# A change to a kernel

A Trainium2 kernel in raw Bass. Each change is traced through the code before it is run; then its result is given, and at the end why.

## The inputs

From the reference program:

~~~python
D_MODEL = 2048
BATCH = 1
SEQ = 1024
DEPTH = 1
CTX_LEN = 256
GRID_W = 64
MIX_WIDTH = D_MODEL
POOL_WIDTH = MIX_WIDTH // 2
SSM_WIDTH = MIX_WIDTH - POOL_WIDTH
POOL_WINDOWS = (2, 4, 8, 16)
POOL_GROUPS = len(POOL_WINDOWS)
POOL_GROUP_W = POOL_WIDTH // POOL_GROUPS
SSM_GROUP_CH = 16
SSM_GROUPS = SSM_WIDTH // SSM_GROUP_CH
SSM_STATE = 64
DT_MIN = 1e-3
DT_MAX = 1e-1
EPS = 1e-6
kernel_name = "hybrid_pool_s5_prefix_dit_block"
_drawn_inputs = setup_inputs
def setup_inputs(seed: int = 0) -> dict:
    key = jax.random.key(seed)
    k = jax.random.split(key, 24)
    nrm = jax.random.normal
    D, G, N, H = D_MODEL, SSM_GROUPS, SSM_STATE, SSM_GROUP_CH
    n_idx = jnp.arange(N, dtype=jnp.float32)
    return {
        "x": nrm(k[0], (BATCH, SEQ, D), jnp.float32),
        "c": nrm(k[1], (BATCH, D), jnp.float32),
        "ctx": nrm(k[2], (BATCH, CTX_LEN, D), jnp.float32),
        "c_ctx": nrm(k[3], (D,), jnp.float32),
        "ada_w": nrm(k[4], (DEPTH, D, 3 * D), jnp.float32) * (0.5 * D ** -0.5),
        "ada_b": 0.01 * nrm(k[5], (DEPTH, 3 * D), jnp.float32),
        "norm_g": 1.0 + 0.01 * nrm(k[6], (DEPTH, D), jnp.float32),
        "in_w": nrm(k[7], (DEPTH, D, 2 * MIX_WIDTH), jnp.float32) * D ** -0.5,
        "pool_w": nrm(k[8], (DEPTH, POOL_GROUPS, POOL_GROUP_W, POOL_GROUP_W), jnp.float32) * POOL_GROUP_W ** -0.5,
        "pool_scale": 1.0 + 0.1 * nrm(k[9], (DEPTH, POOL_WIDTH), jnp.float32),
        "s5_lam_re": -0.5 + 0.01 * nrm(k[10], (DEPTH, 2, G, N), jnp.float32),
        "s5_lam_im": jnp.pi * n_idx + 0.01 * nrm(k[11], (DEPTH, 2, G, N), jnp.float32),
        "s5_log_dt": jax.random.uniform(k[12], (DEPTH, 2, G), jnp.float32,
                                        minval=math.log(DT_MIN), maxval=math.log(DT_MAX)),
        "s5_b_re": nrm(k[13], (DEPTH, 2, G, N, H), jnp.float32) * (2 * H) ** -0.5,
        "s5_b_im": nrm(k[14], (DEPTH, 2, G, N, H), jnp.float32) * (2 * H) ** -0.5,
        "s5_c_re": nrm(k[15], (DEPTH, 2, G, H, N), jnp.float32) * N ** -0.5,
        "s5_c_im": nrm(k[16], (DEPTH, 2, G, H, N), jnp.float32) * N ** -0.5,
        "s5_d": nrm(k[17], (DEPTH, SSM_WIDTH), jnp.float32),
        "glu_w": nrm(k[18], (DEPTH, SSM_WIDTH, 2 * SSM_WIDTH), jnp.float32) * SSM_WIDTH ** -0.5,
        "glu_b": 0.01 * nrm(k[19], (DEPTH, 2 * SSM_WIDTH), jnp.float32),
        "out_w": nrm(k[20], (DEPTH, MIX_WIDTH, D), jnp.float32) * MIX_WIDTH ** -0.5,
        "final_g": 1.0 + 0.01 * nrm(k[21], (D,), jnp.float32),
    }
def setup_inputs(seed=0):
    import zlib
    import numpy as np
    out = dict(_drawn_inputs(seed))
    spreads = {}
    factors = {'ctx': 64.0,
     'c_ctx': 64.0,
     'ada_b': 8.0,
     'norm_g': 31.402,
     'pool_scale': 4.068,
     's5_lam_re': 64.0,
     's5_lam_im': 54.392,
     's5_log_dt': 64.0,
     's5_b_re': 64.0,
     's5_b_im': 64.0,
     's5_c_re': 64.0,
     's5_c_im': 64.0,
     'glu_b': 64.0,
     'final_g': 29.898}
    for name, (base, spread) in spreads.items():
        noise = np.random.default_rng([zlib.crc32(name.encode()), seed]).standard_normal(out[name].shape)
        drawn = base * np.exp(spread * noise) if base else spread * noise
        out[name] = __import__('jax').numpy.asarray(drawn.astype(out[name].dtype))
    for name, factor in factors.items():
        out[name] = (out[name] * factor).astype(out[name].dtype)
    return out
~~~

## The kernel

This version passes the check below. Parts that the changes do not touch are left out, as marked.

~~~python
import math
from contextlib import ExitStack
import numpy as np
import concourse.bass as bass
from concourse import mybir
D = 2048
T = 1024
TC = 256
GW = 64
GR = T // GW
PW = D // 2
SW = D // 2
WINDOWS = (2, 4, 8, 16)
PGW = PW // len(WINDOWS)
SG, SH, SN = 64, 16, 64
KT = D // 128
L = 8
CX, CC = T // L, TC // L
SEQC = CX + CC
XC = SEQC + CC
GQ = 4
NQ = SG // GQ
EPS = 1e-6
NB = 512
LANES = 2 * L - 1
JP = L + 2
V_C, V_CC, V_ADAB, V_NG, V_GLUB, V_PS, V_END = 0, 16, 32, 80, 96, 112, 120
def hybrid_block(nc, x, c, ctx_in, c_ctx, ada_w, ada_b, norm_g, in_w, pool_w, pool_scale,
# ... lines 29 to 31 left out
    ALU = mybir.AluOpType
    ACT = mybir.ActivationFunctionType
    ds = bass.ds
    es = ExitStack()
    with es:
        def sem(name):
            return es.enter_context(nc.semaphore(name))
        def scratch(name, shape):
            kind = "ExternalOutput" if debug else "Internal"
            return nc.dram_tensor(name, shape, f32, kind=kind).ap()
# ... lines 42 to 44 left out
        up_scr = scratch("up_scr", [PW, T])
        pb_scr = scratch("pb_scr", [PW, T])
        yo_scr = scratch("yo_scr", [T, D])
        p_scr = scratch("p_scr", [NQ, 2, L, 2, GQ, SN])
        b_scr = scratch("b_scr", [NQ, 2, SH, 2, GQ, SN])
        ctab = scratch("ctab", [128, SG, 3, SH])
        qtab = scratch("qtab", [128, SG, 2, JP])
        btab = scratch("btab", [128, SG, 2, SH])
        BASE = 16512
        HI, LO, RAW = BASE, BASE + 65536, BASE + 131072
        WHI, WLO = RAW + 8192, RAW + 16384
        SMALL = RAW + 24576
        WK = SMALL + 2528
        def at(name, shape, offset, dt=f32):
            return nc.alloc_sbuf_tensor_at(name, shape, dt, offset=offset)
# ... lines 60 to 65 left out
        def small(name, shape, dt=f32):
            t = at(name, shape, o[0], dt)
            o[0] += (4 * int(np.prod(shape[1:])) + 31) // 32 * 32
            assert o[0] <= WK
            return t
# ... lines 71 to 94 left out
        SA, SB = HI + 49152, RAW
# ... lines 96 to 114 left out
        WORK_BYTES = 46464
# ... lines 116 to 118 left out
        def work(name, shape):
            t = at(name, shape, w_[0])
            w_[0] += 4 * int(np.prod(shape[1:]))
            assert w_[0] <= WK + WORK_BYTES
            return t
        X = work("X", [128, GQ, XC])
        PT = work("PT", [128, 2, GQ * SN])
        BT = work("BT", [128, 2, GQ * SN])
        H = work("H", [128, GQ, 2, CX])
        M = work("M", [128, GQ, L * SH])
        CQ = work("CQ", [128, GQ, 3, SH])
        QQ = work("QQ", [128, GQ, 2, JP])
        BZ = work("BZ", [128, 2, GQ, 2, SH])
        E = work("E", [128, 2, 2, GQ * SN])
        TG = work("TG", [128, 2, 256])
        F = work("F", [128, GQ, 2, JP, SH])
        yst = at("yst", [128, GQ, CX], w_[0])
        strip = work("strip", [SH, GQ, LANES, SH])
        R = work("R", [128, GQ, 2, SEQC])
        TV = work("TV", [128, 2, GQ * JP * SH])
        G = work("G", [128, GQ, 2, SEQC])
        y_in = [at(f"y_in{s}", [128, T], WK + (3072, 15424)[s]) for s in range(2)]
        gate_buf = [at(f"gate_buf{s}", [128, D], HI + 32768 + 8192 * s) for s in range(4)]
        sg = at("sg", [128, T], WK + 12288)
        z_in = at("z_in", [128, T], WK + 4096)
        bf = at("bf", [128, T], WK)
        zp_in = [at(f"zp_in{s}", [128, T], WK + (8192, 45056)[s]) for s in range(2)]
        up_in = [at(f"up_in{s}", [128, 2, T], (WK + 16384, LO + 57344)[s]) for s in range(2)]
        inv_in = at("inv_in", [128, T], WK + 24576)
        PA = at("PA", [128, 2048], WK + 28672)
        PB = at("PB", [128, 2048], WK + 36864)
# ... lines 150 to 159 left out
        S = {}
        def sm(name):
            if name not in S:
                S[name] = es.enter_context(nc.semaphore(name))
            return S[name]
        START = {"bank_free0": 1, "bank_free1": 1, "strip_evicted": 1, "s_read": 1, "y_evicted": 1, "pool_evicted": 1,
                 "zst_stored0": 16, "zst_stored1": 16, "zst_stored2": 16, "zst_stored3": 16, "y_done": 1, "yst_stored": 16, "hs_ready": 1,
                 "s_done": 1, "y_ready": 1, "y_added": 1, "skipped": 1}
        def past(name, n):
            return sm(name), n + START[name]
        ps = es.enter_context(nc.psum_tensor("ps", [128, 8, NB], f32))
        block = es.enter_context(nc.Block())
        PROJ = 12
        T_SSM, T_Z, T_POOL, T_GLU, T_OUT, T_END = 0, 16, 48, 64, 80, 112
        G_SSM, G_Z, G_POOL, G_GLU = 0, 4, 12, 16
        OUT_ORDER = (4, 5, 6, 0, 1, 2, 3, 7)
# ... lines 176 to 182 left out
        def _(sp):
# ... lines 184 to 187 left out
            def apart(semaphore, value):
                sp.wait_ge(semaphore, value)
                sp.sem_inc(sm("sp_passed"), 1)
            def ada_load(k, piece, s, buf=ada_buf):
                sp.dma_start(buf[s][:, :].unsqueeze(1), ada_rows[:, ds(k, 1), piece * D:(piece + 1) * D]) \
                    .then_inc(sm(f"ada_loaded{s}"), 16)
            for s in range(4):
                ada_load(s // 2, s % 2, s)
            with sp.Fori(1, 8) as i:
                for s in range(4):
                    apart(sm("ada_used"), i * 4 + (s - 3))
                    ada_load(i * 2 + s // 2, s % 2, s)
            def raw_free(t):
                apart(sm("w_lo_ready"), t - 1)
            def in_tile(col, a, s):
                sp.dma_start(w_raw[s][:, :].rearrange("p (b n) -> p b n", b=4),
                             in_tiles[:, a, :, ds(col, 256)]).then_inc(sm(f"w_loaded{s}"), 16)
            for j in range(4):
# ... lines 206 to 209 left out
                in_tile(PW, j, j % 2)
            with sp.Fori(1, 4) as i:
                for j in range(4):
                    raw_free(i * 4 + (T_SSM + j))
                    in_tile(i * 256 + PW, j, j % 2)
            def proj_tile(i, j):
                raw_free(i * PROJ + (T_Z + j))
                i_, part = i + j // PROJ, j % PROJ // 4
                in_tile(*(((i_ * 512 + (D + 256 * part)),) if part < 2 else (i_ * 256,)), j % 4, j % 2)
# ... lines 219 to 221 left out
            def load_u(q):
                for g in range(GQ):
                    sp.dma_start(X[:, g, :], u_q[ds(q, 1), :, :, g, :].rearrange("o t h c -> (o t) h c")).then_inc(sm("xq_loaded"), 16)
            def load_powers(q, d_):
                sp.dma_start(PT[:, :, :].rearrange("p a b -> p (a b)"),
                             p_q[ds(q, 1), d_, :, :].rearrange("o t f -> (o t) f").unsqueeze(1).broadcast_to([L, SH, 2 * GQ * SN])) \
                    .then_inc(sm("ptab_loaded"), 16)
                sp.dma_start(BT[:, :, :].rearrange("p a b -> p (a b)"),
                             b_q[ds(q, 1), d_, :, :].broadcast_to([L, SH, 2 * GQ * SN])) \
                    .then_inc(sm("ptab_loaded"), 16)
            def load_c(q):
                sp.dma_start(CQ[:, :, :, :], ctab[:, ds(q * GQ, GQ), :, :]).then_inc(sm("cq_loaded"), 16)
                sp.dma_start(QQ[:, :, :, :], qtab[:, ds(q * GQ, GQ), :, :]).then_inc(sm("cq_loaded"), 16)
            def load_b(q):
                for d_ in range(2):
                    rows = slice(64 * d_, 64 * d_ + 64)
                    sp.dma_start(BZ[rows, d_, :, :, :], btab[rows, ds(q * GQ, GQ), :, :]).then_inc(sm("bz_loaded"), 16)
            y_q = y_scr.rearrange("(q g h) t c -> q t h g c", g=GQ, h=SH)
            def lay_taps(q):
                for t_ in range(L):
                    sp.dma_start(M[SH * t_:SH * (t_ + 1), :, :],
                                 strip[:, :, L - 1 - t_:2 * L - 1 - t_, :].rearrange("p g a b -> p g (a b)")).then_inc(sm("m_loaded"), 16)
            def store_y(q):
                for g in range(GQ):
                    sp.dma_start(y_q[ds(q, 1), :, :, g, :].rearrange("o t h c -> (o t) h c"), yst[:, g, :]) \
                        .then_inc(sm("yst_stored"), 16)
            sp.sem_inc(sm("yst_stored"), START["yst_stored"])
            for j in range(3):
                proj_tile(0, j)
# ... lines 251 to 260 left out
            def proj_block(i, last):
                for j in range(PROJ):
# ... lines 263 to 270 left out
                    elif j == 9:
                        glu_tile_pair(0)
                    if last and j == PROJ - 1:
                        sp.wait_ge(sm("w_used"), T_GLU - 1)
                        for s in range(2):
                            ada_load(s, 2, s, gate_buf)
                        sp.wait_ge(sm("e_ready"), 2 * NQ)
                        sp.wait_ge(*past("s_done", NQ))
                        for k in range(2):
                            sp.dma_start(y_in[k][:, :], y_scr.rearrange("(k p) t c -> k p (t c)", p=128)[k]).then_inc(sm(f"y_loaded{k}"), 16)
                    if r == 0 and more:
                        apart(sm("e_ready"), q * 2 + 2)
                        load_powers(q + 1, 0)
                    if r == 1 and more:
                        apart(sm("e_ready"), q * 2 + 3)
                        load_powers(q + 1, 1)
                        apart(sm("f_ready"), q + 1)
                        load_c(q + 1)
                    if r == 2:
                        if more:
                            load_b(q + 1)
                            apart(*past("skipped", q + 1))
                            load_u(q + 1)
                        if last and a == 3:
                            sp.wait_ge(sm("w_used"), T_GLU)
                            for n in (2, 3):
                                ada_load(n, 2, n, gate_buf)
                        apart(*past("y_evicted", q + 1))
                        store_y(q)
            def glu_tile_pair(i):
                for h, col in enumerate((SW, 0)):
                    raw_free(i * 2 + (T_GLU + h))
                    sp.dma_start(w_raw[h][:, :].rearrange("p (b n) -> p b n", b=8),
                                 glu_tiles[:, :, ds(i * 128 + col, 128)]).then_inc(sm(f"w_loaded{h}"), 16)
            with sp.Fori(0, 3) as i:
                proj_block(i, False)
            proj_block(3, True)
            y_rows = y_scr.rearrange("(k p) t c -> k p (t c)", p=128)
            def load_y(k):
                sp.dma_start(y_in[k % 2][:, :], y_rows[k]).then_inc(sm(f"y_loaded{k % 2}"), 16)
            sp.wait_ge(*past("yst_stored", NQ * 64))
            for k in range(2, 8):
                sp.wait_ge(*past("y_ready", k - 1))
                load_y(k)
                sp.wait_ge(sm("ada_used"), 32 + k - 1)
                ada_load(k + 2, 2, (k + 2) % 4, gate_buf)
            for n in range(10, 16):
                sp.wait_ge(sm("ada_used"), 32 + n - 3)
                ada_load(n, 2, n % 4, gate_buf)
            with sp.Fori(1, 8) as i:
                glu_tile_pair(i)
            with sp.Fori(0, 4) as i:
                for j, a in enumerate(OUT_ORDER):
                    raw_free(i * 8 + (T_OUT + j))
                    sp.dma_start(w_raw[j % 2][:, :].rearrange("p (b n) -> p b n", b=2),
                                 out_tiles[:, a, :, ds(i * NB, NB)]).then_inc(sm(f"w_loaded{j % 2}"), 16)
            for tok in range(8):
                sp.wait_ge(sm("out_a_ready" if tok % 2 == 0 else "out_v_ready"), tok // 2 + 1)
                sp.dma_start(out[0, 128 * tok:128 * (tok + 1), 0:3 * NB], yfin[tok // 4][:, tok % 4, :]).then_inc(sm("stored"), 16)
                sp.wait_ge(sm("out_b_ready"), tok + 1)
                sp.dma_start(out[0, 128 * tok:128 * (tok + 1), 3 * NB:], yb[:, tok, :]).then_inc(sm("stored"), 16)
            sp.wait_ge(sm("stored"), 16 * 16)
        @block.tensor
        def _(pe):
            pe.sem_inc(sm("y_done"), START["y_done"])
            pe.sem_inc(sm("s_done"), START["s_done"])
            def x_transposes(i, s):
                pe.wait_ge(sm("xn_ready"), i + 1)
                for kb in range(4):
                    b = kb % 2
                    n = 2 * i + kb // 2
                    if n > 0:
                        pe.wait_ge(sm(f"tr_evicted{b}"), n)
                    for r in range(4):
                        k = 4 * kb + r
                        mm = pe.transpose(ps[:, 2 + b, 128 * r:128 * (r + 1)], x_tile[s][:, 128 * k:128 * (k + 1)], ident[:, :])
                    mm.then_inc(sm(f"tr_done{b}"), 1)
            def ada_matmuls(n, k, piece, s, first, last):
                pe.wait_ge(sm(f"ada_loaded{s}"), 16 * (n // 4 + 1))
                for q in range(4):
                    mm = pe.matmul(ps[32 * q:32 * q + 2, piece, :], cs[:, k, :], ada_buf[s][:, NB * q:NB * (q + 1)],
                                   start=first, stop=last)
                mm.then_inc(sm("ada_used"), 1)
            pe.wait_ge(sm("ident_ready"), 2)
            pe.wait_ge(sm("vecs_loaded"), 16 * len(vec_src))
# ... lines 356 to 401 left out
            def three(bank, cols, w, a, start, stop):
                (wh, wl), (ah, al) = w, a
                pe.matmul(ps[:, bank, 0:cols], wh, ah, start=start, stop=False)
                pe.matmul(ps[:, bank, 0:cols], wh, al, start=False, stop=False)
                return pe.matmul(ps[:, bank, 0:cols], wl, ah, start=False, stop=stop)
            def in_tile(t, s, j, g, ctx):
# ... lines 408 to 426 left out
                mm.then_inc(sm("w_used"), 1)
            with pe.Fori(0, 4) as i:
                for j in range(4):
                    in_tile(i * 4 + (T_SSM + j), j % 2, j, i + G_SSM, True)
            def ssm_states(q):
                pe.wait_ge(sm("xq_loaded"), q * 64 + 64)
                pe.wait_ge(sm("e_ready"), q * 2 + 2)
                pe.wait_ge(*past("strip_evicted", q))
                pe.wait_ge(*past("skipped", q))
                for g in range(GQ):
                    for ri in range(2):
                        for d_, rhs in ((0, X[:, g, 0:SEQC]), (1, X[:, g, XC - 1:CC - 1:-1])):
                            mm = pe.matmul(ps[64 * d_:64 * d_ + 64, 4 + g, ri * SEQC:(ri + 1) * SEQC],
                                           E[:, d_, ri, SN * g:SN * (g + 1)], rhs, start=True, stop=True)
                mm.then_inc(sm("s_done"), 1)
            def ssm_strips(q):
                pe.wait_ge(sm("f_ready"), q + 1)
                pe.wait_ge(sm("bz_loaded"), q * 32 + 32)
                pe.wait_ge(*past("s_read", q + 1))
                for g in range(GQ):
                    o_ = LANES * SH * (g % 2)
                    for d_, lo_, j0 in ((1, 0, 2), (0, (L - 1) * SH, 0)):
                        for ri in range(2):
                            mm = pe.matmul(ps[0:SH, 4 + g // 2, o_ + lo_:o_ + lo_ + L * SH], BZ[:, d_, g, ri, :],
                                           F[:, g, ri, j0:j0 + L, :].rearrange("p j h -> p (j h)"),
                                           start=(d_ == 1 and ri == 0), stop=(d_ == 0 and ri == 1), skip_group_check=True)
                mm.then_inc(sm("strip_done"), 1)
            def ssm_readout(q):
                pe.wait_ge(sm("m_loaded"), q * 128 + 128)
                pe.wait_ge(*past("hs_ready", q + 1))
                for g in range(GQ):
                    o_ = ps[:, 6, CX * g:CX * (g + 1)]
                    pe.matmul(o_, M[:, g, :], X[:, g, CC:CC + CX], start=True, stop=False)
                    pe.matmul(o_, F[:, g, 0, 1:L + 1, :].rearrange("p j h -> p (j h)"), H[:, g, 0, :], start=False, stop=False)
                    mm = pe.matmul(o_, F[:, g, 1, 1:L + 1, :].rearrange("p j h -> p (j h)"), H[:, g, 1, :], start=False, stop=True)
                mm.then_inc(sm("y_done"), 1)
            pe.wait_ge(*past("bank_free1", G_Z))
            with pe.Fori(0, 4) as i:
                for j in range(PROJ):
                    in_tile(i * PROJ + (T_Z + j), j % 2, j % 4, i * 3 + (G_Z + j // 4), False)
                    (ssm_states, ssm_strips, ssm_readout)[j % 3](i * 4 + j // 3)
            def pool_matmuls(g):
                up = up_in[(g + 1) % 2]
                pe.wait_ge(sm("diff_ready"), g * 2 + 2)
                pe.wait_ge(sm("pw_loaded"), g * 16 + 16)
                pe.wait_ge(*past("pool_evicted", g))
                for mo in range(2):
                    for n in range(2):
                        for k in range(2):
                            mm = pe.matmul(ps[:, 4 + 2 * mo + n, :], pw_in[:, k, 128 * mo:128 * (mo + 1)],
                                           up[:, k, NB * n:NB * (n + 1)], start=k == 0, stop=k == 1)
                    mm.then_inc(sm("pool_done"), 1)
            def gate_matmuls(n):
                pe.wait_ge(sm(f"ada_loaded{n % 4}"), 16 * (8 + n // 4 + 1))
                for q in range(4):
                    mm = pe.matmul(ps[32 * q:32 * q + 1, 7, :], cs[:, n, 0:1], gate_buf[n % 4][:, NB * q:NB * (q + 1)],
                                   start=n == 0, stop=n == 15)
                mm.then_inc(sm("ada_used"), 1)
            def glu_group(i, first=False):
                for h in range(2):
                    pe.wait_ge(sm("w_lo_ready"), i * 2 + (T_GLU + h + 1))
                    pe.wait_ge(*past(f"bank_free{1 - h}", i + G_GLU))
                    for k in range(8):
                        if first and h == 0:
                            pe.wait_ge(*past("y_ready", k + 1))
                        w = (w_hi[h][:, 128 * k:128 * (k + 1)], w_lo[h][:, 128 * k:128 * (k + 1)])
                        for n in range(2):
                            a = (act_hi[:, k, NB * n:NB * (n + 1)], act_lo[:, k, NB * n:NB * (n + 1)])
                            mm = three(2 * (1 - h) + n, NB, w, a, k == 0, k == 7)
                        if k == 7:
                            mm.then_inc(sm("w_used"), 1)
                        if first:
                            gate_matmuls(8 * h + k)
            pe.wait_ge(*past("s_read", NQ))
            glu_group(0, True)
            pe.wait_ge(*past("skipped", NQ))
            pe.wait_ge(sm("gate_row_ready"), 1)
            pool_matmuls(0)
            glu_group(1)
            pool_matmuls(1)
            for g, first, end in ((2, 2, 5), (3, 5, 7)):
                with pe.Fori(first, end) as i:
                    glu_group(i)
                pool_matmuls(g)
            glu_group(7)
            pe.wait_ge(*past("pool_evicted", 4))
            pe.wait_ge(sm("ones_ready"), 1)
            for q in range(4):
                mm = pe.matmul(ps[:, 4 + q, :], ones[32 * q:32 * q + 1, :], gate_row[32 * q:32 * q + 1, :], start=True, stop=True)
            mm.then_inc(sm("gate_done"), 1)
            with pe.Fori(0, 4) as i:
                for j, a_ in enumerate(OUT_ORDER):
                    pe.wait_ge(sm("w_lo_ready"), i * 8 + (T_OUT + j + 1))
# ... lines 520 to 540 left out
        def _(act):
# ... lines 542 to 547 left out
            def split_hi(t, s, n_loaded):
                act.wait_ge(sm(f"w_loaded{s}"), n_loaded)
                if not isinstance(t, int) or t >= 2:
                    act.wait_ge(sm("w_used"), t - 1)
                act.activation(w_hi[s][:, :], w_raw[s][:, :], ACT.Copy).then_inc(sm("w_hi_ready"), 1)
            def tiles(base, per, i, js):
                for j in js:
                    t = (i * per + (base + j))
                    split_hi(t, (base + j) % 2, i * (16 * per // 2) + 16 * ((base + j) // 2 + 1))
# ... lines 557 to 559 left out
            def x_norm(i, s, n_sq, n_ld):
                act.wait_ge(sm(f"xt_loaded{s}"), n_ld)
                for h in range(4):
                    if not isinstance(n_sq, int) or n_sq > 0 or h > 0:
                        act.wait_ge(sm("sq_chain"), n_sq + h)
                    act.activation(sq_junk[:, :], x_tile[s][:, NB * h:NB * (h + 1)], ACT.Square,
                                   accum_out=ssq[:, s, h:h + 1]).then_inc(sm("sq_chain"), 1)
            def x_evict(i, dst, col):
                for kb in (0, 2):
                    act.wait_ge(sm("tr_done0"), 2 * i + kb // 2 + 1)
                    act.activation(dst[:, 4 * kb:4 * kb + 4, ds(col, 128)],
                                   ps[:, 2, :].rearrange("p (r n) -> p r n", r=4), ACT.Copy).then_inc(sm("tr_evicted0"), 1)
            for s in range(2):
                x_norm(s, s, 4 * s, 16)
            for s in range(2):
                x_evict(s, cT, 128 * s)
                x_norm(2 + s, s, 8 + 4 * s, 32)
            with act.Fori(0, 3) as i:
                for s in range(2):
                    x_evict(i * 2 + (2 + s), xT, i * 256 + 128 * s)
# ... lines 580 to 612 left out
            act.dma_start(ctab, c_st[:, :, :, :]).then_inc(sm("params_stored"), 16)
            act.wait_ge(sm("ada_used"), 32)
            for q in range(4):
                e_ = act.activation(ada_row[32 * q:32 * q + 2, :, :], ps[32 * q:32 * q + 2, 0:2, :], ACT.Copy)
            e_.then_inc(sm("ada_row_ready"), 1)
            def h_split(ks):
                with act.Fori(*ks) as k:
                    act.wait_ge(sm("h_scaled"), k + 1)
                    act.activation(act_hi[:, ds(k, 1), :], xT[:, ds(k, 1), :], ACT.Copy).then_inc(sm("h_hi_ready"), 1)
# ... lines 622 to 650 left out
            u_evict(0)
            with act.Fori(1, 4) as i:
                tiles(T_SSM, 4, i, (1, 2, 3, 4))
                u_evict(i)
# ... lines 655 to 672 left out
            def taps(q):
                act.wait_ge(sm("strip_done"), q + 1)
                act.wait_ge(*past("yst_stored", q * 64))
                act.activation(strip[:, :, :, :].rearrange("p (b g) a c -> p b (g a c)", b=2),
                               ps[0:SH, 4:6, 0:2 * LANES * SH], ACT.Copy).then_inc(sm("strip_evicted"), 1)
            def readout(q):
                act.wait_ge(*past("skipped", q + 1))
                act.activation(yst[:, :, :].rearrange("p g c -> p (g c)"), yst[:, :, :].rearrange("p g c -> p (g c)"),
                               ACT.Gelu_apprx_tanh).then_inc(sm("y_evicted"), 1)
            with act.Fori(0, 4) as i:
                for j in range(PROJ):
                    q = i * 4 + j // 3
# ... lines 685 to 691 left out
            act.wait_ge(sm("w_used"), T_GLU)
            with act.Fori(0, 4) as i:
                for s in range(2):
                    act.wait_ge(sm(f"y_loaded{s}"), i * 16 + 16)
                    act.activation(act_hi[:, ds(i * 2 + s, 1), :], y_in[s][:, :].unsqueeze(1), ACT.Copy).then_inc(sm("y_hi_ready"), 1)
            def load_z(i):
                act.dma_start(z_in[:, :], z_scr.rearrange("(k p) t -> k p t", p=128)[ds(i + 8, 1), :, :].rearrange("o p t -> (o p) t")) \
                    .then_inc(sm("zb_loaded"), 16)
            def glu_group(i):
                tiles(T_GLU, 2, i, (1,))
                act.wait_ge(sm("w_used"), i * 2 + (T_GLU + 1))
                if not isinstance(i, int) or i > 0:
                    act.wait_ge(sm("bf_ready"), i)
                for n in range(2):
                    act.activation(sg[:, NB * n:NB * (n + 1)], ps[:, 2 + n, :], ACT.Sigmoid,
                                   bias=b2col[:, ds(i, 1)]).then_inc(sm("sg_ready"), 1)
                act.wait_ge(sm("sg_ready"), i * 2 + 2)
                act.sem_inc(sm("bank_free1"), 1)
                tiles(T_GLU, 2, i, (2,))
            def branch_hi(i, more):
                act.wait_ge(sm("bf_ready"), i + 1)
                act.activation(act_hi[:, ds(i + 8, 1), :], bf[:, :].unsqueeze(1), ACT.Copy).then_inc(sm("br_hi_ready"), 1)
                if more:
                    load_z(i + 1)
# ... lines 716 to 720 left out
            branch_hi(0, True)
            with act.Fori(1, 7) as i:
                glu_group(i)
                branch_hi(i, True)
# ... lines 725 to 735 left out
            def square_sums(i, n_):
                for tok in range(8):
                    act.wait_ge(*past("y_added", i * 8 + tok + 1))
                    if not isinstance(n_, int) or n_ + tok > 0:
                        act.wait_ge(sm("ysq_chain"), n_ + tok)
                    act.activation(sq_junk2[:, :], yb[:, tok, :], ACT.Square, accum_out=ysq[:, tok, ds(i, 1)]) \
                        .then_inc(sm("ysq_chain"), 1)
            tiles(T_OUT, 8, 0, range(2, 9))
            square_sums(0, 0)
            with act.Fori(1, 3) as i:
                tiles(T_OUT, 8, i, range(1, 9))
                square_sums(i, i * 8)
# ... lines 748 to 754 left out
        def _(dve):
            dve.sem_inc(sm("s_read"), START["s_read"])
            dve.sem_inc(sm("pool_evicted"), START["pool_evicted"])
            dve.sem_inc(sm("hs_ready"), START["hs_ready"])
            dve.sem_inc(sm("y_ready"), START["y_ready"])
# ... lines 760 to 762 left out
            def link(ins):
                chained[0] += 1
                ins.then_inc(sm("dve_chain"), 1)
                dve.wait_ge(sm("dve_chain"), chained[1] + chained[0])
            class repeat:
                def __init__(self, lo, hi, per):
                    self.lo, self.hi, self.per, self.f = lo, hi, per, dve.Fori(lo, hi)
                def __enter__(self):
                    i = self.f.__enter__()
                    self.base = chained[0]
                    chained[1] = i * self.per
                    chained[0] -= self.per * self.lo
                    return i
                def __exit__(self, *a):
                    chained[0] += self.per * self.lo
                    assert chained[0] - self.base == self.per, chained[0] - self.base
                    chained[0], chained[1] = self.base + self.per * (self.hi - self.lo), 0
                    return self.f.__exit__(*a)
            TT, TS, STT = dve.tensor_tensor, dve.tensor_scalar, dve.scalar_tensor_tensor
            def rsqrt(r, v, tmp):
                link(TS(r.bitcast(i32), v.bitcast(i32), -0.5, 1597463007.0, ALU.mult, ALU.add))
                for _ in range(3):
                    link(STT(tmp, r, v, r, ALU.mult, ALU.mult))
                    link(TS(tmp, tmp, -0.5, 1.5, ALU.mult, ALU.add))
                    link(TT(r, r, tmp, ALU.mult))
# ... lines 788 to 795 left out
            def x_scale(i, s):
                dve.wait_ge(sm("sq_chain"), i * 4 + 4)
                link(dve.tensor_reduce(rs[:, 0:1], ssq[:, s, :], mybir.AxisListType.X, ALU.add))
                link(TS(rs[:, 1:2], rs[:, 0:1], 1.0 / D, EPS, ALU.mult, ALU.add))
                rsqrt(rs[:, 2:3], rs[:, 1:2], rs[:, 3:4])
                TS(x_tile[s][:, :], x_tile[s][:, :], rs[:, 2:3], None, ALU.mult).then_inc(sm("xn_ready"), 1)
            def x_evict(i, dst, col):
                for kb in (1, 3):
                    dve.wait_ge(sm("tr_done1"), 2 * i + kb // 2 + 1)
                    dve.tensor_copy(dst[:, 4 * kb:4 * kb + 4, ds(col, 128)],
                                    ps[:, 3, :].rearrange("p (r n) -> p r n", r=4)).then_inc(sm("tr_evicted1"), 1)
            for s in range(2):
                x_scale(s, s)
                x_evict(s, cT, 128 * s)
            with repeat(1, 5, 2 * 12) as i:
                for s in range(2):
                    x_scale(i * 2 + s, s)
                    x_evict(i * 2 + s, xT, i * 256 + (128 * s - 256))
            P = {n_: t[:, :] for n_, t in pp.items()}
            def exp(dst, x_, n_, r_, p_, bits):
                MAGIC = 12582912.0
                link(TS(r_, x_, -88.0, 89.0, ALU.max, ALU.min))
                link(TS(n_, r_, 1.0 / math.log(2.0), MAGIC, ALU.mult, ALU.add))
                link(TS(n_, n_, MAGIC, None, ALU.subtract))
                link(STT(r_, n_, -0.693359375, r_, ALU.mult, ALU.add))
                link(STT(r_, n_, 2.12194440e-4, r_, ALU.mult, ALU.add))
                link(TS(p_, r_, 1.0 / 5040, None, ALU.mult))
                for k in (720, 120, 24, 6, 2, 1):
                    link(STT(p_, p_, 1.0 / k, r_, ALU.add, ALU.mult))
                link(TS(bits, n_, 127.0, 8388608.0, ALU.add, ALU.mult))
                link(STT(dst, p_, 1.0, bits.bitcast(f32), ALU.add, ALU.mult))
            def reduce_angle(dst, x_, n_):
                MAGIC = 12582912.0
                link(TS(n_, x_, 1.0 / (2 * math.pi), MAGIC, ALU.mult, ALU.add))
                link(TS(n_, n_, MAGIC, None, ALU.subtract))
                c1 = 6.28125
                c2 = float(np.float32(np.floor((2 * math.pi - c1) * 2 ** 21) / 2 ** 21))
                c3 = 2 * math.pi - c1 - c2
                link(STT(dst, n_, -c1, x_, ALU.mult, ALU.add))
                link(STT(dst, n_, -c2, dst, ALU.mult, ALU.add))
                link(STT(dst, n_, -c3, dst, ALU.mult, ALU.add))
                return TS(dst, dst, -math.pi, math.pi, ALU.max, ALU.min)
# ... lines 838 to 923 left out
            def split_lo(t, s):
                dve.wait_ge(sm("w_hi_ready"), t + 1)
                TT(w_lo[s][:, :], w_raw[s][:, :], w_hi[s][:, :].bitcast(f32), ALU.subtract).then_inc(sm("w_lo_ready"), 1)
            def tiles(base, per, i, js):
                for j in js:
                    split_lo(i * per + (base + j), (base + j) % 2)
            def h_split(lo_, hi_):
                with dve.Fori(lo_, hi_) as k:
                    TS(xT[:, ds(k, 1), :], xT[:, ds(k, 1), :], gmul[:, ds(k, 1), 0], modT[:, 0, ds(k, 1), 0],
                       ALU.mult, ALU.add).then_inc(sm("h_scaled"), 1)
                    dve.wait_ge(sm("h_hi_ready"), k + 1)
                    TT(act_lo[:, ds(k, 1), :], xT[:, ds(k, 1), :], act_hi[:, ds(k, 1), :].bitcast(f32), ALU.subtract) \
                        .then_inc(sm("h_ready"), 1)
# ... lines 937 to 951 left out
            dve.sem_inc(sm("tabs_free"), 1)
            with dve.Fori(1, 4) as i:
                tiles(T_SSM, 4, i, (1, 2, 3, 4))
            dve.wait_ge(sm("w_used"), T_Z)
# ... lines 956 to 963 left out
                def cb(e):
                    return CQ[:, :, e:e + 1, :].broadcast_to([128, GQ, JP, SH])
                def qb(ri):
                    return QQ[:, :, ri, :].unsqueeze(3).broadcast_to([128, GQ, JP, SH])
# ... lines 968 to 1002 left out
            def skip(q):
                dve.wait_ge(*past("y_done", q + 1))
                dve.wait_ge(sm("m_loaded"), q * 128 + 128)
                for g in range(GQ):
                    e_ = STT(yst[:, g, :], X[:, g, CC:CC + CX], dT[:, ds(q * GQ + g, 1)], ps[:, 6, CX * g:CX * (g + 1)],
                             ALU.mult, ALU.add)
                e_.then_inc(sm("skipped"), 1)
            with repeat(0, 4, 4 * (6 + 9 + 6)) as i:
                for j in range(PROJ):
                    if j % 3 == 2:
                        states(i * 4 + j // 3)
                    tiles(T_Z, PROJ, i, (j + 1,))
                    (c_powers, recurrence, skip)[j % 3](i * 4 + j // 3)
            with dve.Fori(0, 4) as i:
                for s in range(2):
                    dve.wait_ge(sm("y_hi_ready"), i * 2 + s + 1)
                    TT(act_lo[:, ds(i * 2 + s, 1), :], y_in[s][:, :].unsqueeze(1), act_hi[:, ds(i * 2 + s, 1), :].bitcast(f32),
                       ALU.subtract).then_inc(sm("y_ready"), 1)
            def glu_group(i):
                tiles(T_GLU, 2, i, (1, 2))
                dve.wait_ge(sm("w_used"), i * 2 + (T_GLU + 2))
                dve.wait_ge(sm("sg_ready"), i * 2 + 2)
                for n in range(2):
                    e_ = STT(sg[:, NB * n:NB * (n + 1)], ps[:, n, :], vT[:, ds(i + V_GLUB, 1)], sg[:, NB * n:NB * (n + 1)],
                             ALU.add, ALU.mult)
                e_.then_inc(sm("bank_free0"), 1)
                dve.wait_ge(*past("bank_free0", i + (G_GLU + 1)))
                if isinstance(i, int) and i == 0:
                    dve.wait_ge(sm("gbias_loaded"), 16)
                    dve.wait_ge(sm("ada_used"), 48)
                    for q in range(4):
                        rows = slice(32 * q, 32 * q + 1)
                        e_ = TT(gate_row[rows, :], ps[rows, 7, :], gate_row[rows, :], ALU.add)
                    e_.then_inc(sm("gate_row_ready"), 1)
                if isinstance(i, int) and i == 7:
                    dve.sem_inc(sm("out_free"), 4)
                dve.wait_ge(sm("zb_loaded"), i * 16 + 16)
                if not isinstance(i, int) or i > 0:
                    dve.wait_ge(sm("br_hi_ready"), i)
                TT(bf[:, :].rearrange("p (c t) -> p t c", t=L), sg[:, :].rearrange("p (t c) -> p t c", t=L),
                   z_in[:, :].rearrange("p (c t) -> p t c", t=L), ALU.mult).then_inc(sm("bf_ready"), 1)
                dve.wait_ge(sm("br_hi_ready"), i + 1)
                TT(act_lo[:, ds(i + 8, 1), :], bf[:, :].unsqueeze(1), act_hi[:, ds(i + 8, 1), :].bitcast(f32), ALU.subtract) \
                    .then_inc(sm("br_ready"), 1)
            def pool_evict(g):
                dve.wait_ge(sm("pool_done"), g * 2 + 2)
                dve.wait_ge(sm("zp_loaded"), g * 32 + 32)
                for mo in range(2):
                    for n in range(2):
                        e_ = STT(up_in[(g + 1) % 2][:, mo, NB * n:NB * (n + 1)], ps[:, 4 + 2 * mo + n, :], vT[:, ds(g * 2 + (V_PS + mo), 1)],
                                 zp_in[mo][:, NB * n:NB * (n + 1)], ALU.mult, ALU.mult)
                e_.then_inc(sm("pool_evicted"), 1)
            glu_group(0)
            pool_evict(0)
            glu_group(1)
            pool_evict(1)
            for g, first, end in ((2, 2, 5), (3, 5, 7)):
                if g == 3:
                    dve.wait_ge(sm("bp_stored"), 48)
                with dve.Fori(first, end) as i:
                    glu_group(i)
                pool_evict(g)
            glu_group(7)
            dve.wait_ge(sm("gate_bc_ready"), 1)
            dve.sem_inc(sm("out_free"), 4)
            tiles(T_OUT, 8, 0, (1,))
            for k in range(8):
                dve.wait_ge(sm("pbr_hi_ready"), k + 1)
                TT(act_lo[:, k, :], pb_in[k % 2][:, :], act_hi[:, k, :].bitcast(f32), ALU.subtract).then_inc(sm("pbr_ready"), 1)
            def out_evict(i):
                dve.wait_ge(sm("yb_stored"), i * 16)
                if not isinstance(i, int) or i > 0:
                    dve.wait_ge(sm("ysq_chain"), i * 8)
                def gated(tok):
                    if tok < 7:
                        dve.wait_ge(sm("tok_done"), i * 7 + tok + 1)
                    else:
                        dve.wait_ge(sm("w_used"), i * 8 + (T_OUT + 8))
                    TT(yb[:, tok, :], ps[:, tok, :], gate_bc[:, ds(i * NB, NB)], ALU.mult).then_inc(sm("out_free"), 1)
                def added(tok):
                    dve.wait_ge(sm("out_free"), i * 8 + (9 + tok))
                    TT(yb[:, tok, :], yb[:, tok, :], xb[:, tok, :], ALU.add).then_inc(sm("y_added"), 1)
# ... lines 1085 to 1096 left out
            out_evict(0)
            with dve.Fori(1, 3) as i:
                tiles(T_OUT, 8, i, range(1, 9))
                out_evict(i)
# ... lines 1101 to 1127 left out
        def _(gp):
            TT = gp.tensor_tensor
            chained = [0, 0]
            def link(ins):
                chained[0] += 1
                ins.then_inc(sm("gp_chain"), 1)
                gp.wait_ge(sm("gp_chain"), chained[1] + chained[0])
            class repeat:
                def __init__(self, lo, hi, per):
                    self.lo, self.hi, self.per, self.f = lo, hi, per, gp.Fori(lo, hi)
                def __enter__(self):
                    i = self.f.__enter__()
                    self.base = chained[0]
                    chained[1] = i * self.per
                    return i
                def __exit__(self, *a):
                    assert self.lo == 0 and chained[0] - self.base == self.per, chained[0] - self.base
                    chained[0], chained[1] = self.base + self.per * self.hi, 0
                    return self.f.__exit__(*a)
# ... lines 1147 to 1150 left out
            def apart(semaphore, value):
                gp.wait_ge(semaphore, value)
                gp.sem_inc(sm("gp_passed"), 1)
            for s in range(2):
                gp.dma_start(x_tile[s][:, :], ctx_in[0, 128 * s:128 * (s + 1), :]).then_inc(sm(f"xt_loaded{s}"), 16)
            with gp.Fori(0, 4) as i:
                for s in range(2):
                    gp.wait_ge(sm("tr_done0"), i * 4 + 2 * s + 2)
# ... lines 1159 to 1184 left out
            spans = [(0, 1, 1), (0, 2, 2), (0, 4, 4), (0, 8, 8), (0, 16, 16), (0, 32, 32), (0, 64, 32), (32, 64, 32),
                     (0, 128, SEQC - 1 - 128)]
            with repeat(0, NQ, 16 + 1 + 4 * len(spans)) as q:
                for d_ in range(2):
                    gp.wait_ge(sm("ptab_loaded"), q * 64 + 32 * (d_ + 1))
# ... lines 1190 to 1197 left out
                        link(TT(E[:, d_, 1, cols], t0[:, 1, :], t1[:, 0, :], ALU.add))
                    gp.sem_inc(sm("e_ready"), 1)
                gp.wait_ge(*past("hs_ready", q))
                link(gp.tensor_copy(R[:, :, :, 1], wT[:, 0:2, ds(q * GQ, GQ)].rearrange("p w g -> p g w")))
                for s0, m, n in spans:
                    src = R[:, :, :, s0 + 1:s0 + n + 1]
                    t0, t1 = (TG[:, i_, 0:GQ * 2 * n].rearrange("p (g ri n) -> p g ri n", g=GQ, ri=2) for i_ in range(2))
                    link(TT(t0, src, R[:, :, 0:1, m:m + 1].broadcast_to([128, GQ, 2, n]), ALU.mult))
                    link(TT(t1, src, R[:, :, 1:2, m:m + 1].broadcast_to([128, GQ, 2, n]), ALU.mult))
                    o_ = slice(m + s0 + 1, m + s0 + 1 + n)
                    link(TT(R[:, :, 0, o_], t0[:, :, 0, :], t1[:, :, 1, :], ALU.subtract))
                    link(TT(R[:, :, 1, o_], t0[:, :, 1, :], t1[:, :, 0, :], ALU.add))
                gp.sem_inc(sm("r_ready"), 1)
            z_rows = z_scr.rearrange("(k p) t -> k p t", p=128)
            up_rows = up_scr.rearrange("(g m p) t -> g p m t", m=2, p=128)
            gp.wait_ge(*past("hs_ready", NQ))
            gp.wait_ge(*past("y_done", NQ))
            gp.wait_ge(*past("yst_stored", NQ * 64))
            gp.wait_ge(sm("w_used"), T_GLU)
            for n in range(4):
                gp.wait_ge(*past(f"zst_stored{n}", 16 * 12))
            gp.memset(ones[:, :], 1.0).then_inc(sm("ones_ready"), 1)
            gp.dma_start(gate_row[0:128:32, :], ada_b[0:1, 2 * D:3 * D].rearrange("o (q n) -> (o q) n", q=4)).then_inc(sm("gbias_loaded"), 16)
            def store_branch(g):
                gp.wait_ge(*past("pool_evicted", g + 1))
                gp.dma_start(pb_scr.rearrange("(g m p) t -> g p m t", m=2, p=128)[g], up_in[(g + 1) % 2][:, :, :]).then_inc(sm("bp_stored"), 16)
            for g, w in enumerate(WINDOWS):
                up = up_in[(g + 1) % 2]
                if g >= 2:
                    store_branch(g - 2)
                    gp.wait_ge(sm("bp_stored"), 16 * (g - 1))
                gp.dma_start(up[:, :, :], up_rows[g]).then_inc(sm("up_loaded"), 16)
                gp.dma_start(inv_in[:, :], inv_count[g:g + 1, :].to_broadcast([128, T])).then_inc(sm("up_loaded"), 16)
                gp.wait_ge(sm("up_loaded"), 32 * (g + 1))
                for m in range(2):
                    half = w // 2
                    rows = GR + w
                    cur, oth = PA, PB
                    x3 = up[:, m, :].rearrange("p (r c) -> p r c", c=GW)
                    d_, n = 1, rows
                    cols = GW + w
                    while d_ < w:
                        n -= d_
                        lastlevel = 2 * d_ == w
                        if d_ == 1:
                            n_out = GR if lastlevel else n
                            width = cols if lastlevel else GW
                            o3 = oth[:, 0:n_out * width].rearrange("p (r c) -> p r c", c=width)
                            if lastlevel:
                                gp.memset(o3[:, :, 0:half], 0.0)
                                gp.memset(o3[:, :, half + GW:], 0.0)
                                o3 = o3[:, :, half:half + GW]
                            if half > 1:
                                gp.memset(o3[:, 0:half - 1, :], 0.0)
# ... lines 1252 to 1263 left out
                        else:
                            link(TT(oth[:, 0:n * GW], cur[:, 0:n * GW], cur[:, d_ * GW:(d_ + n) * GW], ALU.add))
                        cur, oth = oth, cur
                        d_ *= 2
                    d_, n = 1, cols
                    cv = cur[:, 0:GR * cols].rearrange("p (r c) -> p r c", c=cols)
                    while d_ < w:
                        n = GW if 2 * d_ == w else n - d_
                        ov = oth[:, 0:GR * n].rearrange("p (r c) -> p r c", c=n)
                        link(TT(ov, cv[:, :, 0:n], cv[:, :, d_:d_ + n], ALU.add))
                        cur, oth = oth, cur
                        cv = ov
                        d_ *= 2
                    link(TT(cur[:, 0:T], cur[:, 0:T], inv_in[:, :], ALU.mult))
                    link(TT(up[:, m, :], cur[:, 0:T], up[:, m, :], ALU.subtract))
                    gp.sem_inc(sm("diff_ready"), 1)
                if g == 0:
                    gp.wait_ge(*past("y_ready", 8))
                else:
                    gp.wait_ge(*past("pool_evicted", g))
                gp.dma_start(pw_in[:, :, :], pool_w[0, g].rearrange("(k p) n -> p k n", p=128)).then_inc(sm("pw_loaded"), 16)
                for mo in range(2):
                    gp.dma_start(zp_in[mo][:, :], z_rows[2 * g + mo]).then_inc(sm("zp_loaded"), 16)
            store_branch(2)
            store_branch(3)
            gp.wait_ge(sm("bp_stored"), 16 * 4)
            for k in range(8):
                if k >= 2:
                    gp.wait_ge(sm("pbr_ready"), k - 1)
                gp.dma_start(pb_in[k % 2][:, :], pb_scr[128 * k:128 * (k + 1), :]).then_inc(sm(f"pb_loaded{k % 2}"), 16)
            gp.dma_start(fg_bc[:, :], final_g.unsqueeze(0).to_broadcast([128, D])).then_inc(sm("fg_loaded"), 16)
            gp.wait_ge(sm("pbr_ready"), 8)
            x_v = x[0].rearrange("(a p) n -> p a n", p=128)
            yo_v = yo_scr.rearrange("(a p) n -> p a n", p=128)
            with gp.Fori(0, 3) as i:
                apart(*past("y_added", i * 8))
                gp.dma_start(xb[:, :, :], x_v[:, :, ds(i * NB, NB)]).then_inc(sm("xb_loaded"), 16)
                apart(*past("y_added", i * 8 + 8))
                gp.dma_start(yo_v[:, :, ds(i * NB, NB)], yb[:, :, :]).then_inc(sm("yb_stored"), 16)
            apart(*past("y_added", 24))
            gp.dma_start(xb[:, :, :], x_v[:, :, 3 * NB:]).then_inc(sm("xb_loaded"), 16)
            gp.wait_ge(sm("yb_stored"), 48)
            gp.wait_ge(sm("w_used"), T_END - 5)
            for tok in range(8):
                gp.dma_start(yfin[tok // 4][:, tok % 4, :], yo_v[:, tok, 0:3 * NB]).then_inc(sm(f"yfin_loaded{tok}"), 16)
_INS = ["x", "c", "ctx", "c_ctx", "ada_w", "ada_b", "norm_g", "in_w", "pool_w", "pool_scale", "s5_lam_re", "s5_lam_im",
        "s5_log_dt", "s5_b_re", "s5_b_im", "s5_c_re", "s5_c_im", "s5_d", "glu_w", "glu_b", "out_w", "final_g"]
_OUTS = [((1, T, D), "float32")]
def _inv_counts():
    def counts(n, w):
        t = np.arange(n)
        return np.clip(t + w - w // 2, 0, n) - np.clip(t - w // 2, 0, n)
    return np.stack([(1.0 / np.outer(counts(GR, w), counts(GW, w))).reshape(T) for w in WINDOWS]).astype(np.float32)
def kernel(**inputs):
# ... lines 1318 to 1323 left out
    for name in _INS:
        a = _np.ascontiguousarray(inputs[name])
        arrays[f"in_{name}_dram"] = a
        args.append(nc.dram_tensor(f"in_{name}_dram", a.shape, _mybir.dt.from_np(a.dtype), kind="ExternalInput").ap())
    a = _inv_counts()
    arrays["inv_count_dram"] = a
    args.append(nc.dram_tensor("inv_count_dram", a.shape, _mybir.dt.from_np(a.dtype), kind="ExternalInput").ap())
    for i, (shape, dtype) in enumerate(_OUTS):
        dt = _mybir.dt.from_np(_np.dtype(dtype))
        args.append(nc.dram_tensor(f"out_{i}_dram", shape, dt, kind="ExternalOutput").ap())
# ... lines 1334 to 1337 left out
~~~

## The check

Each version is built for the chip and then run in the instruction-level simulator with its race detector on. The run must end, and the outputs must be finite and agree with the reference within bounds. A version can fail by a data race, a semaphore race, a deadlock, NaN or inf, wrong values, a read of memory that it has not written, or a refusal by the build. The simulator fills memory that was never written with NaN and refuses most reads of bytes that still belong to an earlier tile.

## Change 1, to the kernel above

~~~diff
--- before.py
+++ after.py
@@ -293,8 +293,7 @@
                             load_u(q + 1)
                         if last and a == 3:
                             sp.wait_ge(sm("w_used"), T_GLU)
-                            for n in (2, 3):
-                                ada_load(n, 2, n, gate_buf)
+                            ada_load(2, 2, 2, gate_buf)
                         apart(*past("y_evicted", q + 1))
                         store_y(q)
             def glu_tile_pair(i):
@@ -308,17 +307,30 @@
             y_rows = y_scr.rearrange("(k p) t c -> k p (t c)", p=128)
             def load_y(k):
                 sp.dma_start(y_in[k % 2][:, :], y_rows[k]).then_inc(sm(f"y_loaded{k % 2}"), 16)
-            sp.wait_ge(*past("yst_stored", NQ * 64))
+            sp.wait_ge(*past("yst_stored", (NQ - 2) * 64))
             for k in range(2, 8):
+                if k == 7:
+                    sp.wait_ge(*past("yst_stored", NQ * 64))
                 sp.wait_ge(*past("y_ready", k - 1))
                 load_y(k)
-                sp.wait_ge(sm("ada_used"), 32 + k - 1)
-                ada_load(k + 2, 2, (k + 2) % 4, gate_buf)
-            for n in range(10, 16):
+                sp.wait_ge(sm("ada_used"), 32 + k - 2)
+                ada_load(k + 1, 2, (k + 1) % 4, gate_buf)
+            for n in range(9, 16):
                 sp.wait_ge(sm("ada_used"), 32 + n - 3)
                 ada_load(n, 2, n % 4, gate_buf)
-            with sp.Fori(1, 8) as i:
+            def store_branch(g):
+                sp.wait_ge(*past("pool_evicted", g + 1))
+                sp.dma_start(pb_scr.rearrange("(g m p) t -> g p m t", m=2, p=128)[g], up_in[(g + 1) % 2][:, :, :]).then_inc(sm(f"bp_stored{(g + 1) % 2}"), 16)
+            glu_tile_pair(1)
+            glu_tile_pair(2)
+            store_branch(0)
+            glu_tile_pair(3)
+            store_branch(1)
+            with sp.Fori(4, 7) as i:
                 glu_tile_pair(i)
+            store_branch(2)
+            glu_tile_pair(7)
+            store_branch(3)
             with sp.Fori(0, 4) as i:
                 for j, a in enumerate(OUT_ORDER):
                     raw_free(i * 8 + (T_OUT + j))
@@ -1058,7 +1070,7 @@
             pool_evict(1)
             for g, first, end in ((2, 2, 5), (3, 5, 7)):
                 if g == 3:
-                    dve.wait_ge(sm("bp_stored"), 48)
+                    dve.wait_ge(sm("bp_stored1"), 32)
                 with dve.Fori(first, end) as i:
                     glu_group(i)
                 pool_evict(g)
@@ -1218,14 +1230,10 @@
                 gp.wait_ge(*past(f"zst_stored{n}", 16 * 12))
             gp.memset(ones[:, :], 1.0).then_inc(sm("ones_ready"), 1)
             gp.dma_start(gate_row[0:128:32, :], ada_b[0:1, 2 * D:3 * D].rearrange("o (q n) -> (o q) n", q=4)).then_inc(sm("gbias_loaded"), 16)
-            def store_branch(g):
-                gp.wait_ge(*past("pool_evicted", g + 1))
-                gp.dma_start(pb_scr.rearrange("(g m p) t -> g p m t", m=2, p=128)[g], up_in[(g + 1) % 2][:, :, :]).then_inc(sm("bp_stored"), 16)
             for g, w in enumerate(WINDOWS):
                 up = up_in[(g + 1) % 2]
                 if g >= 2:
-                    store_branch(g - 2)
-                    gp.wait_ge(sm("bp_stored"), 16 * (g - 1))
+                    gp.wait_ge(sm(f"bp_stored{(g + 1) % 2}"), 16)
                 gp.dma_start(up[:, :, :], up_rows[g]).then_inc(sm("up_loaded"), 16)
                 gp.dma_start(inv_in[:, :], inv_count[g:g + 1, :].to_broadcast([128, T])).then_inc(sm("up_loaded"), 16)
                 gp.wait_ge(sm("up_loaded"), 32 * (g + 1))
@@ -1284,9 +1292,8 @@
                 gp.dma_start(pw_in[:, :, :], pool_w[0, g].rearrange("(k p) n -> p k n", p=128)).then_inc(sm("pw_loaded"), 16)
                 for mo in range(2):
                     gp.dma_start(zp_in[mo][:, :], z_rows[2 * g + mo]).then_inc(sm("zp_loaded"), 16)
-            store_branch(2)
-            store_branch(3)
-            gp.wait_ge(sm("bp_stored"), 16 * 4)
+            gp.wait_ge(sm("bp_stored0"), 32)
+            gp.wait_ge(sm("bp_stored1"), 32)
             for k in range(8):
                 if k >= 2:
                     gp.wait_ge(sm("pbr_ready"), k - 1)
~~~

### Trace

1. The diff, hunk by hunk.
 - `proj_block` tail (SP): the `gate_buf` load of n=3 is dropped, and n=2 stays.
 - SP after `proj_block`: the `yst_stored` wait falls to `(NQ - 2) * 64`, with the full one at k=7. Gate loads become n=k+1 behind `ada_used` 32+k-2, then n=9..15.
 - SP again: `store_branch` moves here on semaphores `bp_stored0`/`bp_stored1`. It is placed after pair 2 (g=0), pair 3 (g=1), `Fori(4, 7)` (g=2) and pair 7 (g=3).
 - DVE: the `bp_stored` 48 wait before g==3 becomes `bp_stored1` 32.
 - GpSimd: its `store_branch` calls go. At g>=2 it waits for 16 on the parity semaphore, and before the `pb_in` loads for 32 on both.

2. Gate load order. Load n writes `gate_buf[n % 4]`, so for n>=4 the matmul n-4 must be done, which is `ada_used` >= 32+n-3. With n=k+1 this is 32+k-2, the value written. k=2 loads n=3 at value 32, into a slot with no earlier gate use. k=5 loads n=6 at 35, so gates 0..2 are done and slot 2 is free. k=7 loads n=8 at 37, and n=9 then waits for 38. Could the later load of n=3 starve PE? Gate 3 follows GLU k=3, which needs y 3. SP issues load 3 at k=2, after `y_ready` 1 and with `ada_used` 32 already met. At k=7 the wait is for gates 0..4, whose loads were issued by k=3 and whose y chunks 0..4 by k=4. No cycle forms here. Earlier HI readers are behind the `w_used` T_GLU wait, which SP still passes first.

3. Does the reduced `yst_stored` wait expose y rows not yet in DRAM? `y_rows[k]` covers 128 channels, that is quads 2k and 2k+1, since a quad is 64 channels. k=2..6 needs quads 4..13, worth 14*64+16 = 912. ACT's `taps(q)` waits for q*64+16 before quad q is evicted, so store 14 is issued only after stores 0..13 are complete. Thus 912 cannot be filled by a later store's partial increments. Row 7 needs quads 14 and 15, and `if k == 7` waits for the full 1024+16 ahead of `load_y(7)`. The load targets `y_in[0]`/`y_in[1]` stay behind `y_ready` k-1. The rows are safe.

4. Does the parity semaphore cover the reuse of `up_in`? g=0 and g=2 use `up_in[1]` and `bp_stored1`; g=1 and g=3 use `up_in[0]` and `bp_stored0`. At g=2 GpSimd waits for `bp_stored1` 16, which is store 0. At g=3 it waits for `bp_stored0` 16, which is store 1. Two stores on one parity are never in flight together, because the second needs `pool_evicted` of a group whose load waited for the first. The final waits of 32 each cover all four stores before `pb_scr` is read. SP waits `pool_evicted` g+1 before each store. The data order holds.

5. What does DVE's `bp_stored1` 32 protect? `up_in[1]` sits at LO+57344, and LO..LO+65536 holds sixteen 4096-byte chunks if `act_lo` lies there, as the offsets suggest (its declaration is left out). Chunks 14 and 15 are written in `glu_group(6)` and `glu_group(7)`. Stores 0 and 2 are what must be finished, and 32 counts exactly those. The value is right; what remains is whether SP can reach store 2 while DVE stands at this wait.

6. Counting `w_lo_ready`. `split_lo(t, s)` adds 1 per tile, and PE waits for t+1 for tile t, so the value after tile t is t+1. The last projection trip splits up to T_Z+48 = 64. `glu_group(i)` on DVE runs `tiles(T_GLU, 2, i, (1, 2))`, so it splits tiles 65+2i and 66+2i. Group 0 gives 65 and 66; group 1 gives 67 and 68; group 4 gives 73 and 74, leaving the semaphore at 75. Group 5 would split 75 and 76.

7. SP's early stores by hand. Pair i loads tiles 64+2i+h after `w_lo_ready` >= 63+2i+h. Pair 2 needs 67 and 68; 68 is tile 67, split in group 1. DVE reaches group 1 after `pool_evict(0)` without any store, so store 0 is issued. Pair 3 needs 69 and 70; 70 is tile 69 from group 2, after `pool_evict(1)`, which needs only the g=0 and g=1 loads. Store 1 follows. GpSimd g=2 then gets its 16 and g=3 its own. This part moves forward.

8. `Fori(4, 7)`. Pair 4 needs 71 and 72, met by tiles 70 and 71 (groups 2 and 3). Pair 5 needs 73 and 74, met by tiles 72 and 73 (groups 3 and 4). Pair 6 with h=0 is tile 76 and needs 75, met when group 4 has split tile 74. Pair 6 with h=1 is tile 77 and needs 76, which is the split of tile 75. Only `glu_group(5)` splits that tile.

9. DVE at that point. The tuple `(2, 2, 5)` runs groups 2, 3, 4 and `pool_evict(2)`. Then g == 3 executes `dve.wait_ge(sm("bp_stored1"), 32)` before `Fori(5, 7)`. Only stores 0 and 2 raise `bp_stored1`, so it stands at 16 until store 2. `store_branch(2)` stands on SP after the whole `Fori(4, 7)`, hence behind pair 6, h=1. SP waits for `w_lo_ready` 76 with 75 reached; DVE waits for `bp_stored1` 32 with 16 reached. Neither depends on timing.

10. Can another engine break the cycle? In the printed code `w_lo_ready` is raised only in `split_lo` on DVE, and `bp_stored1` only in SP's `store_branch`. ACT may have made `w_hi` of tile 75, since pair 5 is loaded, but that does not raise `w_lo_ready`. Before the change the stores were issued from GpSimd, which waits on no weight tile there, so the DVE wait could always be met. The left-out part of `proj_block` lies before this and does not alter the counts.

11. Weighing. The gate slots, the y rows and the parity counts close. The circular wait between SP's tile 77 and DVE's g == 3 wait is met on every schedule, before any output is stored. The forecast is a deadlock.

Verdict before the run: it deadlocks (chance of passing: 3 in 100).

### Result

The version deadlocked.

~~~text
DeadlockException: Deadlock detected!
simulate(): machine quiescent with 5 timeline(s) still parked — deadlock:
  Core 0: SP waits for DVE, DVE waits for SP.
  The program has branches, so an instruction said to be still to come may never run.
  Core 0: SP is stuck at I-1126 (EventSemaphore, just before kernel.py:302): w_lo_ready (Sem111) is 75 and must be >= 76. DVE I-6733 (TensorTensor, kernel.py:938) would add 1, but comes 3 instructions after I-6724, where DVE is stuck; 26 more instructions would add to it.
  Core 0: DVE is stuck at I-6724 (RegisterMove, just before kernel.py:938): bp_stored1 (Sem132) is 16 and must be >= 32. SP I-1133 (DMACopy, kernel.py:323) would add 16, but comes 5 instructions after I-1126, where SP is stuck.
  Core 0: PE is stuck at I-3585 (EventSemaphore, just before kernel.py:416): w_lo_ready (Sem111) is 75 and must be >= 76. DVE I-6733 (TensorTensor, kernel.py:938) would add 1, but comes 3 instructions after I-6724, where DVE is stuck; 26 more instructions would add to it.
  Core 0: ACT is stuck at I-7859 (FusedRegOps, just before kernel.py:725): bf_ready (Sem200) is 5 and must be >= 6. DVE I-6759 (TensorTensor, kernel.py:1054) would add 1, but comes 13 instructions after I-6724, where DVE is stuck; 1 more instruction would add to it.
  Core 0: PL is stuck at I-7624 (EventSemaphore, just before kernel.py:1300): bp_stored0 (Sem133) is 16 and must be >= 32. SP I-1141 (DMACopy, kernel.py:323) would add 16, but comes 10 instructions after I-1126, where SP is stuck.
~~~

## Trying a fix

Steps 8 and 9 found this cycle: SP waits for `w_lo_ready` 76 at 75, and DVE for `bp_stored1` 32 at 16. Store 2 must be issued before pair 6 but after pair 5, because `glu_group(4)` splits tile 74 before `pool_evict(2)`.

~~~diff
--- before.py
+++ after.py
@@ -327,7 +327,8 @@
             glu_tile_pair(3)
             store_branch(1)
-            with sp.Fori(4, 7) as i:
+            with sp.Fori(4, 6) as i:
                 glu_tile_pair(i)
             store_branch(2)
+            glu_tile_pair(6)
             glu_tile_pair(7)
             store_branch(3)
~~~

Pair 5 needs at most `w_lo_ready` 74, which group 4 reaches with tile 73. Group 4 then finishes, and `pool_evict(2)` releases store 2 and the DVE wait. Group 5 splits tile 75 for pair 6. Store 3 needs group 6, whose tile 78 comes from pair 7, still issued first. Tile 80 follows store 3, but only group 7 needs it. The remaining risk is a left-out use of the old semaphore or of `up_in` later in the run. Chance of passing: 88 in 100.

The patched version passed the check.

The pass confirms that store 2 ahead of pair 6 cures the cycle; no chip ran the patched version. All waits stay, and only the issue of tile 76 ahead of `pool_evict(2)` is given up; tile 77 needs the split of tile 75, which comes after `pool_evict(2)` in any case. "before pair 6 but after pair 5" is stricter than the code: store 2 may stand anywhere after tile 74 and before tile 77. "only group 7 needs it" is false: PE's output loop also waits for tile 80.

## Why change 1 failed

The rule comes from the code's two in-order waits, and the message confirms it: a load paced by DVE's splits may not stand ahead of a store for which DVE waits before the split in question. Before the change GpSimd issued the stores, and after its `w_used` wait for `T_GLU`, which stands ahead of all of them, it waited on no weight-tile semaphore until the last was issued. A chip would likely hang too (not run): the Trainium skill, in "Debugging Trainium Hangs", lists unsatisfiable semaphore waits as a usual cause.

The trace in hindsight. The forecast was right, by the real cause. Steps 8 and 9 decided it, and both hold.

Recounted: the 912 of step 3, the gate values 32 to 38 of step 2 and the tile counts of steps 6 to 8 all agree with the code.

Step 5 inferred the place of `act_lo`, whose declaration is left out, and said so; the finding does not depend on it. The patched version keeps the gate-load order, the reduced `yst_stored` wait and the parity semaphores, so its pass supports steps 2 to 4 in the simulator.

To carry over. When a store moves to a queue that also issues paced loads, take every wait ahead of the store on that queue, those of a loop's last trip included, and check that each can be satisfied without that store, whether the engine that must satisfy it waits for the store directly or through another engine.
